# A change to a kernel

A Trainium2 kernel in raw Bass. Each change is traced through the code before it is run; then its result is given, and at the end why.

## The inputs

From the reference program:

~~~python
D_MODEL = 1024
BATCH = 1
SEQ = 512
DEPTH = 2
GRID_W = 64
CTX_LEN = 256
N_MIXERS = 2
N_RWKV = (DEPTH + N_MIXERS - 1) // N_MIXERS
N_MLA = DEPTH // N_MIXERS
NORM_EPS = 1e-6
RWKV_HEAD = 64
RWKV_HEADS = D_MODEL // RWKV_HEAD
DECAY_LORA = 64
ICLR_LORA = 64
GN_EPS = 64e-5
N_DIR = 2
MLA_HEADS = 16
QK_NOPE = 64
QK_ROPE = 32
V_HEAD = 64
Q_LORA = 384
KV_LORA = 256
MLA_GATE = MLA_HEADS * V_HEAD
MLA_IN = Q_LORA + KV_LORA + QK_ROPE + MLA_GATE
ROPE_THETA = 10000.0
Q_BLOCK = 128
HEAD_DIM = 64
BLK = 128
WINDOW = 128
EPS = 1e-6
NEG = -1e30
N_HEADS_A = 8
N_KV_A = 2
GROUP_A = N_HEADS_A // N_KV_A
N_HEADS_B = 8
N_KV_B = 2
GROUP_B = N_HEADS_B // N_KV_B
QA_W = N_HEADS_A * HEAD_DIM
KVA_W = N_KV_A * HEAD_DIM
QB_W = N_HEADS_B * HEAD_DIM
KVB_W = N_KV_B * HEAD_DIM
IN_AB = QA_W + 2 * KVA_W + QB_W + 2 * KVB_W
AB_SPLITS = (QA_W, QA_W + KVA_W, QA_W + 2 * KVA_W, QA_W + 2 * KVA_W + QB_W, QA_W + 2 * KVA_W + QB_W + KVB_W)
MIX_AB = QA_W + QB_W
N_HEADS_C = 8
N_GROUPS = 4
def setup_inputs(seed=0):
    out = dict(first_inputs(seed))
    for name, value in second_inputs(seed + 1).items():
        if name != "x":
            out[name + "_2"] = value
    return out
def setup_inputs(seed=0):
    import zlib
    import numpy as np
    out = dict(_drawn_inputs(seed))
    spreads = {}
    factors = {'norm_g': 2.991,
     'rwkv_w1': 6.669,
     'rwkv_w2': 5.363,
     'rwkv_a0': 5.872,
     'rwkv_k_a': 2.826,
     'rwkv_lnx_g': 4.849,
     'rwkv_lnx_b': 8.0,
     'mla_q_norm_g': 8.0,
     'mla_kv_norm_g': 8.0,
     'b_mod_2': 3.394,
     'norm_mix_2': 5.014,
     'qn_a_2': 8.0,
     'kn_a_2': 8.0,
     'sink_a_2': 8.0,
     'qn_b_2': 8.0,
     'kn_b_2': 8.0,
     'qn_c_2': 7.024,
     'kn_c_2': 7.927,
     'subln_c_2': 4.755,
     'b_group_2': 8.0,
     'b_expert_2': 5.936}
    for name, (base, spread) in spreads.items():
        noise = np.random.default_rng([zlib.crc32(name.encode()), seed]).standard_normal(out[name].shape)
        drawn = base * np.exp(spread * noise) if base else spread * noise
        out[name] = __import__('jax').numpy.asarray(drawn.astype(out[name].dtype))
    for name, factor in factors.items():
        out[name] = (out[name] * factor).astype(out[name].dtype)
    return out
~~~

## The kernel

This version passes the check below. Parts that the changes do not touch are left out, as marked.

~~~python
import math
import numpy as np
import concourse.bass as bass
from concourse import mybir
F32 = mybir.dt.float32
U32 = mybir.dt.uint32
ALU = mybir.AluOpType
ACT = mybir.ActivationFunctionType
AX = mybir.AxisListType
D = 1024
TX = 512
TC = 256
T = TX + TC
KT = 8
CH = 64
# ... lines 16 to 21 stand in the diff
        a = np.asarray(a, np.float32)
        full = np.zeros((128, a.shape[1]), np.float32)
        full[:a.shape[0]] = a
        cols[name] = (sum(p.shape[1] for p in parts), a.shape[1])
# ... lines 26 to 48 left out
    put("over", np.tile(96.0 * (31 - np.arange(32))[None, :], (128, 1)))
# ... lines 50 to 80 left out
    return cols, np.concatenate(parts, axis=1)
CC, CONSTS = const_table()
CTOT = CONSTS.shape[1]
class Sems:
    KEPT = ("w_landed",)
    def __init__(self, nc):
        self.nc, self.had = nc, {}
# ... lines 88 to 95 left out
class Steps:
    def __init__(self, sem, *rounds):
        self.sem = sem
        self.rounds = [{n: i for i, n in enumerate(r)} for r in rounds]
        self.base = [sum(len(r) for r in rounds[:i]) for i in range(len(rounds) + 1)]
# ... lines 101 to 103 left out
class Plan:
    def __init__(self, nc, arena, ps, I, out, scr, prm):
        self.nc, self.I, self.out, self.scr, self.prm = nc, I, out, scr, prm
        self.s = Sems(nc)
        self.arena, self.ps = arena, ps
        self.top = 0
        self.where = {}
        self.landed = {}
        self.X = self.take(KT, T)
        self.slots = [self.take(SLOT) for _ in range(2)]
        self.PRM = self.take(sum(n for _, n in prm.values()))
        self.base = ("ident", "ones", "bd", "eps", "fold")
        self.place(*self.base)
        self.MODS = [self.take(24, 2), self.take(24, 2), self.take(48, 2), self.take(48, 2)]
        self.cv = self.take(KT, 32)
        self.carried = arena[:, ARENA - T:ARENA]
    def take(self, *shape):
        n = int(np.prod(shape))
        ap = self.arena[:, self.top:self.top + n]
        self.top += n
        assert self.top <= ARENA, self.top
        if len(shape) == 1:
            return ap
        names = "abcd"[:len(shape)]
        return ap.rearrange(f"p ({' '.join(names)}) -> p {' '.join(names)}", **dict(zip(names, shape)))
# ... lines 129 to 139 left out
    def land(self, slot):
        name = f"w_landed{slot}"
        self.landed[name] = self.landed.get(name, 0) + 16
        return self.s[name], self.landed[name]
def kview(slot, kt, n):
    return slot[:, 0:kt * n].rearrange("p (k n) -> p k n", k=kt)
def kchunk(w, n0, n):
    return w.rearrange("(k p) n -> p k n", p=128)[:, :, n0:n0 + n]
# ... lines 148 to 168 left out
def root(K, act, sem, done, dst, src, scale):
    act.activation(dst, src, ACT.Ln, scale=scale, bias=K.C("eps")[:, 0:1]).then_inc(sem, 1)
    act.wait_ge(sem, done + 1)
    act.activation(dst, dst, ACT.Exp, scale=-0.5).then_inc(sem, 1)
class Sums:
    def __init__(self, K, name, SQ, rstd, n):
        self.K, self.SQ, self.rstd, self.n = K, SQ, rstd, n
        self.segs = SEGS if n == T else ((0, TX),)
        s = K.s
        self.sq, self.summed, self.rooted = s[f"{name}_sq"], s[f"{name}_summed"], s[f"{name}_rooted"]
        self.parts = KT
# ... lines 180 to 184 left out
    def pe_sum(self, pe, k):
        K, SQ = self.K, self.SQ[k % len(self.SQ)]
# ... lines 187 to 194 left out
class TokenSums(Sums):
    def __init__(self, K, name, SQ, rstd):
        super().__init__(K, name, SQ, rstd, T)
        self.parts = T // 128
# ... lines 199 to 203 left out
        K, (b, c) = self.K, divmod(t, 3)
        pe.wait_ge(self.sq, t + 1)
        mm(pe, K.ps[:, b, 128 * c:128 * c + 128], [(K.C("ones"), self.SQ[t % 2][:, k, :]) for k in range(KT)]).then_inc(self.summed, 1)
class Norm:
    def __init__(self, K, name, H, rstd, GS, g, MOD, sh, sc, sums=None, n=T):
        self.K, self.H, self.rstd, self.GS, self.sums = K, H, rstd, GS, sums
        self.g, self.MOD, self.sh, self.sc = g, MOD, sh, sc
        s = K.s
        self.gain, self.scaled, self.made = s[f"{name}_gain"], s[f"{name}_scaled"], s[f"{name}_made"]
        self.streams = ((0, 0, TX), (1, TX, TC)) if n == T else ((0, 0, TX),)
        self.ready = KT * len(self.streams)
# ... lines 215 to 218 left out
    def dve_gains(self, dve):
        GS, MOD = self.GS, self.MOD
# ... lines 221 to 248 left out
class OutProj:
    def __init__(self, K, name, w, O, MOD, gate, streams, free, first=2):
        self.K, self.w, self.O, self.MOD, self.gate, self.streams = K, w, O, MOD, gate, streams
        self.done, self.added = K.s[f"{name}_out_mm"], K.s[f"{name}_out_added"]
        self.free, self.first, self.banks = free, first, 8 - first
        self.wt = [K.land(i) for i in range(2)]
        self.total = 8 * len(streams)
# ... lines 256 to 259 left out
    def sp(self, sp):
        for c in range(2):
            sem, value = self.free[c]
            sp.wait_ge(sem, value)
            sp.dma_start(kview(self.K.slots[c], KT, 512), kchunk(self.w, c * 512, 512)).then_inc(self.wt[c][0], 16)
    def pe(self, pe, sums):
        K, i = self.K, 0
        for m in range(8):
# ... lines 268 to 271 left out
            for v, a, n in self.streams:
                if i >= self.banks:
                    pe.wait_ge(self.added, i - self.banks + 1)
                mm(pe, self.bank(i)[:, 0:n], [(w[:, k, j * 128:(j + 1) * 128], self.O[:, k, a:a + n]) for k in range(KT)]
                   ).then_inc(self.done, 1)
# ... lines 277 to 284 left out
    def dve(self, dve):
        K, i = self.K, 0
        for m in range(8):
            for v, a, n in self.streams:
                dve.wait_ge(self.done, i + 1)
# ... lines 290 to 292 left out
class Ahead:
    def __init__(self, K, srcs, free):
        self.K, self.srcs, self.free = K, srcs, free
        self.land = [K.land(i) for i in range(2)]
    def sp(self, sp):
        for i, (kt, n, src) in enumerate(self.srcs):
            sp.wait_ge(*self.free[i])
            sp.dma_start(kview(self.K.slots[i], kt, n), src).then_inc(self.land[i][0], 16)
REC_CONSTS = ("em0", "em1", "lm0", "lm1", "reset")
class RwkvIn:
    def __init__(self, K):
        self.K, self.s = K, K.s
        self.TW, self.TA = K.take(T), K.take(T)
        self.inner = K.top
        self.slots = [*K.slots, K.take(SLOT)]
# ... lines 308 to 320 left out
        self.land = [K.land(c % 3) for c in range(10)]
        self.used = [8 * (c + 1) for c in range(8)] + [66, 68]
    def over(self, e):
        s = self.s
        e.wait_ge(s["in_mm"], 68)
        e.wait_ge(s["in_evac"], 68)
        e.wait_ge(s["in_lerp"], 48)
    def sp(self, sp):
        K, s = self.K, self.s
# ... lines 330 to 335 left out
        for c in range(6):
            sp.dma_start(kview(self.modslots[c], KT, 512), kchunk(K.I["mod_w"][0], c * 512, 512)).then_inc(self.modland[c][0], 16)
        for c, (w, n0, n) in enumerate(self.chunks):
# ... lines 339 to 342 left out
            sp.dma_start(kview(self.slots[c % 3], KT, n), kchunk(w, n0, n)).then_inc(self.land[c][0], 16)
        for name in REC_CONSTS:
            sp.dma_start(K.where[name], K.const(name)).then_inc(s["rec_consts"], 16)
    def pe(self, pe):
        K, s = self.K, self.s
# ... lines 348 to 364 left out
        for c, (_, _, n) in enumerate(self.chunks):
            w = kview(self.slots[c % 3], KT, n)
            pe.wait_ge(*self.land[c])
# ... lines 368 to 377 left out
        K, s = self.K, self.s
# ... lines 379 to 405 left out
    def dve(self, dve):
        K, s = self.K, self.s
# ... lines 408 to 416 left out
        H, XX, LP = self.H, self.XX, self.LP
# ... lines 418 to 431 left out
    def pool(self, pool):
        K, s = self.K, self.s
        H, XX = self.H, self.XX
# ... lines 435 to 455 left out
class HeadPair:
    def __init__(self, K):
        self.R, self.K, self.V, self.kk = (K.take(T) for _ in range(4))
class OperandSet:
    def __init__(self, K):
        self.AR, self.EM, self.LM = (K.take(4, 2, 64) for _ in range(3))
        self.BKt = K.take(2, 4, 64)
        self.Vt = K.take(4, 64)
class Recurrence:
    BEHIND = 7
    FIRST, LAST = -34, 305
# ... lines 467 to 469 left out
    def __init__(self, K, into):
        self.K, self.s, self.into = K, K.s, into
        s = K.s
        self.TW, self.TA = into.TW, into.TA
        K.top = into.inner
# ... lines 475 to 487 left out
        self.SP, self.Us, self.Gs = ([K.take(64) for _ in range(2)] for _ in range(3))
# ... lines 489 to 565 left out
    def sp(self, sp):
        K, s = self.K, self.s
# ... lines 568 to 580 left out
        for r in range(24, 36):
            sp.dma_start(K.scr["yb"][r * 128:(r + 1) * 128].rearrange("p (c n) -> p c n", n=128),
                         K.const("zero")[:, 0:128].unsqueeze(1).broadcast_to([128, 8, 128])).then_inc(s["yb_zero"], 16)
# ... lines 584 to 611 left out
        K, s, i = self.K, self.s, 2 * w + d
        out, into = s[f"raw{d}_out"], s[f"raw{d}_in"]
# ... lines 614 to 625 left out
        K, s = self.K, self.s
# ... lines 627 to 644 left out
    def sp_mod(self, sp, c):
        w, _, n, _, _, _ = self.chunks[c]
        sp.dma_start(kview(self.K.slots[1], KT, 512), kchunk(w, n * 512, 512)).then_inc(self.modland[c][0], 16)
    def pe(self, pe):
        K, s = self.K, self.s
# ... lines 650 to 652 left out
        for t, d, u, b in self.beats():
# ... lines 654 to 670 left out
            if d == 1:
                self.pe_heads(pe, t)
                if due := self.mod_due(t):
# ... lines 674 to 678 left out
                    if step == 0:
                        pe.wait_ge(*self.modland[i])
                        mod_sums(pe, ps[:, 7, :], K.cv, kview(K.slots[1], KT, 512)).then_inc(s["mod_sums"], 1)
# ... lines 682 to 686 left out
        K, i = self.K, 2 * w + d
# ... lines 688 to 765 left out
        K, bd = self.K, self.K.C("bd")
# ... lines 767 to 792 left out
        K, s, ps = self.K, self.s, self.K.ps
# ... lines 794 to 855 left out
        K, s, ps = self.K, self.s, self.K.ps
# ... lines 857 to 893 left out
        K, s, ps = self.K, self.s, self.K.ps
# ... lines 895 to 925 left out
        K, c = self.K, (ci if d == 0 else 3 - ci)
# ... lines 927 to 952 left out
        K, inm, inv = self.K, self.inm[d], self.inv[d]
# ... lines 954 to 956 left out
    def dve_operands(self, dve, d, w, b):
        K, i, m = self.K, 2 * w + d, w // 3
# ... lines 959 to 965 left out
        if b == 0:
# ... lines 967 to 975 left out
            if d == 1:
                dve.tensor_tensor(c_, lw, c_, ALU.subtract).then_inc(up, 1)
                dve.wait_ge(up, opv.at(i, "rev"))
                dve.tensor_tensor(c4, c4, pc.unsqueeze(2).broadcast_to([128, 4, 64]), ALU.add).then_inc(up, 1)
# ... lines 980 to 1005 left out
        K, i = self.K, 2 * w + d
# ... lines 1007 to 1027 left out
    def dve_diag(self, dve, w, part):
# ... lines 1029 to 1037 left out
        for b in ((2, 4), (8,))[part]:
# ... lines 1039 to 1053 left out
            for k in range(n):
                out = corner[:, :, k, :] if b == 2 else corner[:, k, :, :]
                dve.tensor_reduce(out.unsqueeze(3), self.piece(W, b, k), AX.X, ALU.add).then_inc(dv.sem, 1)
# ... lines 1057 to 1061 left out
        K, s, ps = self.K, self.s, self.K.ps
# ... lines 1063 to 1103 left out
    def over(self, e):
        s = self.s
        e.wait_ge(self.tlv.sem, self.tlv.at(7, "out"))
        e.wait_ge(s["mod_added"], 30)
        e.wait_ge(s["yb_zero"], 192)
        e.wait_ge(s["o_stored0"], 64)
        e.wait_ge(s["o_stored1"], 64)
class RwkvOut:
    def __init__(self, K, into, rec):
        self.K, self.s, self.rec = K, K.s, rec
        K.top = into.inner
        self.O = K.take(KT, T)
        self.proj = OutProj(K, "rwkv", K.I["rwkv_w_out"], self.O, K.MODS[0], 16, ((0, 0, TX), (1, TX, TC)),
                            ((rec.opm.sem, 48), (K.s["mod_sums"], 30)))
    def sp(self, sp):
        self.proj.sp(sp)
        self.rec.over(sp)
        sp.dma_start(self.O, self.K.scr["rkvg"][4].rearrange("k p t -> p k t")).then_inc(self.s["o_landed"], 16)
# ... lines 1122 to 1129 left out
    def over(self, e):
        e.wait_ge(self.proj.added, self.proj.total)
class Heads:
    def __init__(self, K, name, jobs, width, scale, value_banks):
        self.K, self.jobs, self.scale, self.value_banks = K, jobs, scale, value_banks
        s = K.s
        self.P = [K.take(T) for _ in range(4)]
        self.PT = [K.take(6, 128) for _ in range(2)]
        self.small = [K.take(8) for _ in range(12)]
        self.width = width
        self.scored, self.turned, self.valued = s[f"{name}_scored"], s[f"{name}_turned"], s[f"{name}_valued"]
        self.max, self.expd, self.sums, self.out = s[f"{name}_max"], s[f"{name}_exp"], s[f"{name}_sums"], s[f"{name}_out"]
        self.pt0, self.pt1 = s[f"{name}_pt0"], s[f"{name}_pt1"]
        self.max_at, self.exp_at, self.sums_at = [0], [0], [0]
        for q, k, segs, masks, sink, v, kts, dst in jobs:
            copies = len(self.pieces(segs, masks)) if masks is not None else 0
            self.max_at.append(self.max_at[-1] + copies + (2 if sink is None else 3))
            self.exp_at.append(self.exp_at[-1] + (1 if sink is None else 2))
            self.sums_at.append(self.sums_at[-1] + (1 if sink is None else 2))
# ... lines 1149 to 1163 left out
        _, _, segs, masks, _, _, _, _ = self.jobs[n]
# ... lines 1165 to 1174 left out
        q, k, segs, _, _, _, _, _ = self.jobs[n]
# ... lines 1176 to 1181 left out
        K, P = self.K, self.P[n % 4]
# ... lines 1183 to 1188 left out
        _, _, _, _, _, v, kts, dst = self.jobs[n]
# ... lines 1190 to 1204 left out
        _, _, _, _, sink, _, _, _ = self.jobs[n]
        src, dst, _ = self.view(n)
# ... lines 1207 to 1214 left out
        _, _, segs, masks, sink, _, _, _ = self.jobs[n]
        src, _, _ = self.view(n)
# ... lines 1217 to 1282 left out
    def over(self, e):
        N = len(self.jobs)
        e.wait_ge(self.out, N)
        e.wait_ge(self.pt1, N)
        e.wait_ge(self.sums, self.sums_at[N])
class MlaIn:
    def __init__(self, K, before):
        self.K, self.s, self.before = K, K.s, before
        K.place("mC", "mS", "mP")
        self.GATE = K.take(KT, TX)
        self.QC, self.KC, self.KPE = K.take(3, TX), K.take(2, T), K.take(T)
        self.rstd, GS = K.take(T), K.take(KT, 2)
        self.inner = K.top
        self.slots = [*K.slots, K.take(SLOT), K.take(SLOT)]
        self.H = K.take(KT, T)
        self.sq, self.rk, self.kw = K.take(5, T), K.take(T), K.take(SLOT)
        self.sums = Sums(K, "mlan", [self.sq[:, k, :] for k in range(2)], self.rstd, T)
        self.norm = Norm(K, "mlan", self.H, self.rstd, GS, K.PR("norm_g1"), K.MODS[1], 0, 8, self.sums)
        self.chunks = [(0, 384), (384, 288), (672, 512), (1184, 512)]
        self.land = [K.land(i) for i in range(4)]
        self.land_qb = [K.land(i) for i in range(2)]
    def over(self, e):
        s = self.s
        e.wait_ge(s["mla_evac"], 17)
        e.wait_ge(s["mla_lat"], 8)
        e.wait_ge(s["mla_rope_pool"], 2)
        e.wait_ge(s["ctx2_landed"], 16)
    def sp(self, sp):
        K, s = self.K, self.s
        win = K.I["mla_w_in"]
        for c, (n0, n) in enumerate(self.chunks):
            if c < 2:
                sp.wait_ge(self.before.proj.done, 8 * (c + 1))
            else:
                self.before.over(sp)
            sp.dma_start(kview(self.slots[c], KT, n), kchunk(win, n0, n)).then_inc(self.land[c][0], 16)
# ... lines 1319 to 1323 left out
        for c in range(2):
            sp.wait_ge(s["mla_mm"], (3, 9)[c])
            sp.dma_start(kview(K.slots[c], 3, 768), kchunk(K.I["mla_w_qb"], 768 * c, 768)).then_inc(self.land_qb[c][0], 16)
# ... lines 1327 to 1337 left out
    def pe(self, pe):
        K, s, ps = self.K, self.s, self.K.ps
        groups = [(i, self.land[c] if i in (0, 3, 9, 13) else None, kview(self.slots[c], KT, self.chunks[c][1])[:, :, c0:c0 + cn], ps[0:cn, i % 5, 0:n], a, n)
                  for i, (c, c0, cn, a, n) in enumerate(self.groups())]
        for c in range(2):
            pe.wait_ge(*self.land[c])
        self.norm.pe_first(pe, [(out, w, a, n, s["mla_mm"]) for _, _, w, out, a, n in groups[0:5]])
        for i, land, w, out, a, n in groups[5:]:
            if land:
                pe.wait_ge(*land)
# ... lines 1348 to 1362 left out
        K, s, ps = self.K, self.s, self.K.ps
# ... lines 1364 to 1388 left out
        K, s, ps = self.K, self.s, self.K.ps
# ... lines 1390 to 1409 left out
        K, s = self.K, self.s
# ... lines 1411 to 1415 left out
class MlaHeads:
    def __init__(self, K, into):
        self.K, self.s, self.into = K, K.s, into
        K.top = into.inner
        self.VV, self.OT = K.take(6, D), K.take(4, D)
        self.Qs, self.Ks = [K.take(TX) for _ in range(2)], [K.take(T) for _ in range(2)]
        self.rt = K.take(TX)
        jobs = []
        for h in range(16):
            for qb in range(4):
                jobs.append((self.Qs[h % 2][0:96, qb * 128:(qb + 1) * 128], self.Ks[h % 2][0:96, :], SEGS, None, None,
                             self.VV[:, :, 64 * h:64 * h + 64], range(6), self.OT[:, qb, 64 * h:64 * h + 64]))
        self.heads = Heads(K, "mla", jobs, 64, 1.0 / math.sqrt(96), (6,))
        s = K.s
        self.mm, self.evac = s["mlah_mm"], s["mlah_evac"]
        self.O = None
# ... lines 1432 to 1439 left out
    def over(self, e):
        self.heads.over(e)
# ... lines 1442 to 1449 left out
        K, s, into, ps = self.K, self.s, self.into, self.K.ps
# ... lines 1451 to 1506 left out
        K, s, ps = self.K, self.s, self.K.ps
# ... lines 1508 to 1521 left out
        K, s = self.K, self.s
# ... lines 1523 to 1533 left out
class MlaOut:
    def __init__(self, K, into, heads):
        self.K, self.s, self.into, self.heads = K, K.s, into, heads
        self.O = K.take(KT, TX)
        self.proj = OutProj(K, "mla", K.I["mla_w_out"], self.O, K.MODS[1], 16, ((0, 0, TX),),
                            ((heads.mm, heads.mm_at(7, "q")), (heads.mm, heads.mm_at(15, "q"))), first=3)
# ... lines 1540 to 1542 left out
        K, s = self.K, self.s
# ... lines 1544 to 1552 left out
        K, s = self.K, self.s
# ... lines 1554 to 1560 left out
    def over(self, e):
        e.wait_ge(self.proj.added, self.proj.total)
class FinalNorm:
    def __init__(self, K, heads, before):
        self.K, self.s, self.heads, self.before = K, K.s, heads, before
        K.top = heads.into.inner
        self.CQ, self.SQ = K.take(KT, TC), [[K.take(TX) for _ in range(2)] for _ in range(2)]
        self.r, self.rr, self.ms = K.take(TX), K.take(TX), K.take(T)
    def pe_context(self, pe):
        K, s = self.K, self.s
# ... lines 1571 to 1573 left out
        K, s = self.K, self.s
# ... lines 1575 to 1578 left out
    def act(self, act):
        K, s = self.K, self.s
# ... lines 1581 to 1583 left out
        for k in range(KT):
            self.before.proj.wait_tile(act, k)
# ... lines 1586 to 1590 left out
        act.activation(self.r, K.ps[:, 0, :], ACT.Ln, scale=1.0 / D, bias=K.C("eps")[:, 0:1]).then_inc(rooted, 1)
# ... lines 1592 to 1597 left out
        K, s = self.K, self.s
# ... lines 1599 to 1605 left out
    def over(self, e):
        e.wait_ge(self.s["fin_vec"], 8)
        e.wait_ge(self.s["fin_rooted"], 5)
class Rope:
    def __init__(self, K, name, tiles, gains, units, tables):
        self.K, self.tiles, self.gains, self.units, self.tables = K, tiles, gains, units, tables
        self.tmp = [K.take(TX) for _ in range(2)]
        self.Z = [K.take(T) for _ in range(3)]
        self.R = [K.take(2, TX) for _ in range(2)]
        s = K.s
        self.sq, self.taken, self.summed, self.rooted = s[f"{name}_sq"], s[f"{name}_taken"], s[f"{name}_ssum"], s[f"{name}_sroot"]
        self.swapped = [s[f"{name}_swapped{i}"] for i in range(3)]
        self.cos, self.sin, self.added, self.scaled = s[f"{name}_cos"], s[f"{name}_sin"], s[f"{name}_added"], s[f"{name}_sscaled"]
        self.items = [(z, a, w) for z, tile in enumerate(tiles) for a, w in (SEGS if tile.shape[1] == T else ((0, TX),))]
# ... lines 1620 to 1643 left out
    def sp(self, sp, first=0, last=None):
# ... lines 1645 to 1652 left out
    def pool(self, pool):
        for z, tile in enumerate(self.tiles):
# ... lines 1655 to 1657 left out
            pool.tensor_tensor(tile, tile, self.tables[0][:, 0:tile.shape[1]], ALU.mult).then_inc(self.cos, 1)
    def dve_turn(self, dve, z):
        tile, Z = self.tiles[z], self.Z[z % 3][:, 0:self.tiles[z].shape[1]]
        dve.wait_ge(self.swapped[z % 3], 64 * (z // 3 + 1))
        dve.tensor_tensor(Z, Z, self.tables[1][:, 0:tile.shape[1]], ALU.mult).then_inc(self.sin, 1)
# ... lines 1663 to 1669 left out
        dve.tensor_tensor(rows, rows, self.R[u % 2][:, :, 0:w], ALU.mult).then_inc(self.scaled, 1)
    def over(self, e):
# ... lines 1672 to 1678 stand in the diff
        self.QK = [K.take(5, T) for _ in range(2)]
        self.VT = K.take(6, 2, 128)
        GS = K.take(KT, 2)
        self.inner = K.top
        tiles = [self.QK[h][:, m, :] for h in range(2) for m in range(5)]
        self.rope = Rope(K, "ab", tiles, [K.PR(("kn_" if m == 4 else "qn_") + "ab"[h])[:, 0:1] for h in range(2) for m in range(5)],
                         [t.rearrange("p (j n) -> p j n", j=2) for t in tiles], (K.C("aC"), K.C("aR")))
        self.slots = [*K.slots, K.take(SLOT), K.take(SLOT)]
        self.norm = Norm(K, "ab", K.take(KT, T), K.carried, GS, K.PR("norm_mix0"), K.MODS[2], 0, 8)
        self.land = [*ahead.land, K.land(2), K.land(3)]
    ITEMS, VALUES = 20, 12
    def sp(self, sp):
        K, s = self.K, self.s
        for c in range(2, 4):
            n = (512, 256)[c % 2]
            sp.dma_start(kview(self.slots[c], KT, n), kchunk(K.I["w_in_ab"], 768 * (c // 2) + 512 * (c % 2), n)).then_inc(self.land[c][0], 16)
# ... lines 1695 to 1697 left out
    def pe(self, pe):
        K, s, H, rope = self.K, self.s, self.norm.H, self.rope
# ... lines 1700 to 1703 left out
        pe.wait_ge(*self.land[0])
# ... lines 1705 to 1707 left out
        for i in range(4, self.ITEMS):
            _, a, n = rope.items[i]
            half, e = divmod(i, 10)
            if (half, e) in ((0, 8), (1, 0), (1, 8)):
                pe.wait_ge(*self.land[2 * half + e // 8])
# ... lines 1713 to 1728 left out
        K, s = self.K, self.s
# ... lines 1730 to 1760 left out
    def over(self, e):
        self.rope.over(e)
        e.wait_ge(self.s["ab_evac"], self.VALUES)
class AbHeads:
    SCALE = 64 ** -0.5
# ... lines 1766 to 1776 stand in the diff
        self.scored, self.turned, self.valued = s["abh_scored"], s["abh_turned"], s["abh_valued"]
        self.max, self.expd, self.normed, self.out = s["abh_max"], s["abh_exp"], s["abh_normed"], s["abh_out"]
        self.pt, self.sinks, self.sums = s["abh_pt"], s["abh_sinks"], s["abh_sums"]
        self.sink_at = [2 * sum(h == 0 for h, _, _ in self.rows[:n]) for n in range(self.N + 1)]
        self.sum_at = [sum(2 - h for h, _, _ in self.rows[:n]) for n in range(self.N + 1)]
# ... lines 1782 to 1785 left out
        half, _, qb = self.rows[n]
# ... lines 1787 to 1795 left out
        return sum(w for _, w in self.keys(n))
# ... lines 1797 to 1805 left out
        half, _, qb = self.rows[n]
        if half or qb >= 4:
            return []
        K, w = self.K, self.keys(n)[0][1]
# ... lines 1810 to 1827 left out
        K, into = self.K, self.into
# ... lines 1829 to 1858 left out
        half, m, _ = self.rows[n]
        pe.wait_ge(self.pt, 2 * n + 2)
        pe.wait_ge(self.expd, min(2 * n + 8, 2 * self.N))
        tiles, out = self.tiles(n), self.values_at(n)
# ... lines 1863 to 1879 left out
        K, ps = self.K, self.K.ps
# ... lines 1881 to 1902 left out
    def dve(self, dve):
        K = self.K
# ... lines 1905 to 1907 left out
        for what, n in self.rounds(((0, "max"), (4, "out"), (1, "norm"))):
# ... lines 1909 to 1932 left out
            else:
                dve.wait_ge(self.valued, n + 1)
                dve.tensor_copy(self.O[:, 4 * half + m, qb * 128:(qb + 1) * 128], self.values_at(n)).then_inc(self.out, 1)
    def over(self, e):
# ... lines 1937 to 1943 stand in the diff
    def pe(self, pe, sums):
        self.heads.over(pe)
        self.proj.pe(pe, sums)
    def act(self, act, sums):
        self.proj.act(act, sums)
    def dve(self, dve):
        self.proj.dve(dve)
    def over(self, e):
        e.wait_ge(self.proj.added, self.proj.total)
# ... lines 1953 to 1959 stand in the diff
        self.Qs, self.Ks, self.VV = K.take(8, TX), K.take(8, T), K.take(6, D)
        self.inner = K.top
        K.place(*self.consts)
        GS = K.take(KT, 2)
# ... lines 1964 to 1967 left out
        self.slots = [*K.slots, K.take(SLOT)]
        self.norm = Norm(K, "c", K.take(KT, T), K.carried, GS, K.PR("norm_mix1"), K.MODS[3], 0, 8)
        self.land = [*ahead.land, *(K.land(c % 3) for c in range(2, 6))]
    ITEMS, VALUES = 24, 12
    ENDS = (4, 8, 16, 24, 30, 36)
    def sp(self, sp):
        K, s = self.K, self.s
        for c in range(2, 6):
            if c >= 3:
                sp.wait_ge(s["c_mm"], self.ENDS[c - 3])
            sp.dma_start(kview(self.slots[c % 3], KT, 512), kchunk(K.I["w_in_c"], 512 * c, 512)).then_inc(self.land[c][0], 16)
# ... lines 1979 to 1987 left out
    def weights(self, pe, i, c):
        if i == (0, *self.ENDS)[c]:
            pe.wait_ge(*self.land[c])
        return kview(self.slots[c % 3], KT, 512)
    def pe(self, pe):
        K, s, H, rope = self.K, self.s, self.norm.H, self.rope
# ... lines 1994 to 2017 left out
        K, s = self.K, self.s
# ... lines 2019 to 2033 left out
        K, s, rope = self.K, self.s, self.rope
# ... lines 2035 to 2055 left out
    def over(self, e):
        self.rope.over(e)
        e.wait_ge(self.s["c_evac"], self.VALUES)
class CHeads:
    SCALE = 64 ** -0.5
    JOBS = 32
# ... lines 2062 to 2072 stand in the diff
        self.pt, self.squared = s["ch_pt"], s["ch_squared"]
    def scores_at(self, n, c):
        b = 2 * ((2 * n + c) % 3)
# ... lines 2076 to 2078 left out
    def rows(self, n):
        h, qb = divmod(n, 4)
        return self.OT[:, qb, 128 * h:128 * h + 128]
# ... lines 2082 to 2087 left out
        K, ps = self.K, self.K.ps
# ... lines 2089 to 2156 left out
                dve.tensor_scalar(self.rows(n), self.values_at(n), sm[:, 4:5], None, ALU.mult).then_inc(self.out, 1)
    def over(self, e):
        e.wait_ge(self.squared, self.JOBS)
# ... lines 2160 to 2165 stand in the diff
    def sp(self, sp):
        self.proj.sp(sp)
    def pe(self, pe, sums):
        K, s = self.K, self.s
        self.heads.over(pe)
        for i in range(8):
            qb, c = divmod(i, 2)
            pe.wait_ge(s["c_sub"], 3 + qb)
            turn4(pe, K.ps[:, i, :], [self.heads.OT[:, qb, m * 128:(m + 1) * 128] for m in range(4 * c, 4 * c + 4)], K.C("ident")
# ... lines 2175 to 2177 left out
        self.proj.pe(pe, sums)
    def act(self, act, sums):
        K, s, SS = self.K, self.s, self.heads.SS
# ... lines 2181 to 2187 left out
    def dve(self, dve):
        K, s, SS, sub = self.K, self.s, self.heads.SS, self.s["c_sub"]
# ... lines 2190 to 2194 left out
        for qb in range(4):
            rows = self.heads.OT[:, qb, :].rearrange("p (h n) -> p h n", h=8)
            dve.tensor_tensor(rows, rows, SS[:, qb, :].unsqueeze(2).broadcast_to([128, 8, 128]), ALU.mult).then_inc(sub, 1)
# ... lines 2198 to 2202 left out
    def over(self, e):
        e.wait_ge(self.proj.added, self.proj.total)
ROWS = 96
RING = 8
# ... lines 2207 to 2221 left out
class Blocks:
    def __init__(self, K, moe, tag, xs):
        self.K, self.moe, self.xs, self.n = K, moe, xs, len(xs)
        s = K.s
        self.ab, self.y, self.p = s[f"{tag}_ab"], s[f"{tag}_y"], s[f"{tag}_p"]
        self.silu, self.bt, self.sum, self.prod, self.at = (s[f"{tag}_{w}"] for w in ("silu", "bt", "sum", "prod", "at"))
        self.y0, self.y1 = s[f"{tag}_y0"], s[f"{tag}_y1"]
        self.turned, self.ht0, self.ht1 = s[f"{tag}_turned"], s[f"{tag}_ht0"], s[f"{tag}_ht1"]
        self.gathered = [s[f"{tag}_gathered{i}"] for i in range(3)]
        self.stored = [s[f"{tag}_stored{i}"] for i in range(2)]
        self.order = [(i - w // 2, w) for i in range(self.n + 1) for w in range(3) if 0 <= i - w // 2 < self.n]
        self.place = {bw: q for q, bw in enumerate(self.order)}
    def over(self, e):
        e.wait_ge(self.y, self.n)
        e.wait_ge(self.y0, 3 * self.n)
        e.wait_ge(self.y1, self.n)
        for i in range(2):
            e.wait_ge(self.stored[i], 16 * ((self.n + 1 - i) // 2))
    def weight(self, i, w):
        slot = self.moe.slots[self.place[i, w] % RING]
        return kview(slot, 8, 512) if w < 2 else kview(slot, 4, 1024)
# ... lines 2243 to 2246 left out
        K = self.K
# ... lines 2248 to 2257 left out
    def pe(self, pe):
        K, ps = self.K, self.K.ps
        self.pe_turn(pe, 0)
        for i in range(self.n + 1):
            if i < self.n:
# ... lines 2263 to 2270 left out
                strips(pe, ps[:, b, :], ps[:, b + 1, :], HT, self.weight(i, 0), self.weight(i, 1), 8).then_inc(self.ab, 1)
            if i + 1 < self.n:
                self.pe_turn(pe, i + 1)
            if i:
                AT, w2 = self.moe.AT[(i - 1) % 2], self.weight(i - 1, 2)
# ... lines 2276 to 2280 left out
                strips(pe, ps[:, 6, :], ps[:, 7, :], AT, w2[:, :, 0:512], w2[:, :, 512:1024], 4).then_inc(self.y, 1)
# ... lines 2282 to 2294 left out
        K, ps = self.K, self.K.ps
# ... lines 2296 to 2327 left out
        ps, moe = self.K.ps, self.moe
# ... lines 2329 to 2348 left out
    def pool(self, pool):
        moe = self.moe
        for i in range(self.n):
            if i >= 3:
                pool.wait_ge(self.turned, 2 * (i - 3) + 2)
            x = self.xs[i]
            pool.indirect_dma_start(out=moe.HG[i % 3][0:ROWS, :], out_offset=None, in_=self.K.scr["htok"][0:moe.nt, :],
                                    in_offset=bass.IndirectOffsetOnAxis(ap=moe.IDX[0:ROWS, x:x + 1], axis=0)).then_inc(self.gathered[i % 3], 16)
class ExpertBlocks(Blocks):
    def __init__(self, K, moe, tag):
        super().__init__(K, moe, tag, range(32))
        self.lands = [K.land(q % RING) for q in range(len(self.order))]
    def landed(self, i, w):
        return self.lands[self.place[i, w]]
    def sp(self, sp):
        I, l = self.K.I, self.moe.layer
        for q, (i, w) in enumerate(self.order):
            if q < RING:
# ... lines 2367 to 2374 stand in the diff
        self.sems = [K.s[f"{tag}_w{i}"] for i in range(RING)]
    def landed(self, i, w):
        q = self.place[i, w]
        return self.sems[q % RING], 16 * (q // RING + 1)
    def sp(self, sp):
        I, l, experts = self.K.I, self.moe.layer, {}
        for q, (i, w) in enumerate(self.order):
            if w == 0:
                experts[i] = sp.value_load(self.moe.EXI[0:1, i:i + 1].bitcast(mybir.dt.int32), min_val=0, max_val=31)
# ... lines 2384 to 2390 stand in the diff
        self.sem, self.n = sem, 0
    def __call__(self, ins):
# ... lines 2393 to 2400 stand in the diff
        self.NX = 2 * nt // ROWS
        self.NB = 32 + self.NX
        self.tag = f"moe{layer}"
        self.consts = ("tri", "eidx", "over", "jidx", "tokid", "edge", "place", "more")
# ... lines 2405 to 2410 left out
        self.DST, self.WTS, self.blk = K.take(2, tiles), K.take(2, tiles), K.take(2, tiles)
        self.DIX = K.take(2, tiles).bitcast(U32)
        self.IDX = K.take(48).bitcast(U32)
# ... lines 2414 to 2421 stand in the diff
        assert K.top <= early + 3 * D + 2 * KT * ROWS
        K.top = early
        self.HG = [K.take(D) for _ in range(3)]
# ... lines 2425 to 2427 left out
        self.YS = [K.take(D) for _ in range(2)]
        inner = K.top
        H = K.take(KT, T)
        self.HTOK = [K.take(D), K.take(D), *self.YS]
        K.top = inner
        self.slots += [K.take(SLOT), K.take(SLOT)]
        K.top = inner
        self.SQ = [K.take(KT, 128) for _ in range(2)]
        K.top = inner
# ... lines 2437 to 2446 left out
        self.experts, self.gate = s[f"{t}_experts"], s[f"{t}_gate"]
# ... lines 2448 to 2451 left out
        self.all_used = self.mixturned, 1
    def stored(self, e):
# ... lines 2454 to 2463 stand in the diff
    def over(self, e):
        e.wait_ge(self.added, 8 * self.tiles)
    def when_more(self, e, body):
        self.blocks.over(e)
        e.wait_ge(self.experts, 2)
        with e.If(e.value_load(self.EXN[0:1, 0:1].bitcast(mybir.dt.int32), min_val=0, max_val=self.NX) > 0):
            body(e)
# ... lines 2471 to 2477 stand in the diff
        self.blocks.sp(sp)
        self.when_more(sp, self.more.sp)
# ... lines 2480 to 2542 left out
    def act(self, act, after=None):
# ... lines 2544 to 2556 left out
        act.wait_ge(self.experts, 3)
# ... lines 2558 to 2566 left out
    def dve(self, dve):
# ... lines 2568 to 2576 left out
        dve.tensor_tensor(self.L, ps[:, 4, 0:36 * self.tiles].rearrange("p (t n) -> p t n", n=36),
                          K.PR(f"rb{self.layer}").unsqueeze(1).broadcast_to([128, self.tiles, 36]), ALU.add).then_inc(self.logged, 1)
# ... lines 2579 to 2677 left out
    def dve_more(self, dve):
        K, did, ove = self.K, self.chain, self.ove
        did(dve.tensor_tensor(self.cmp, bcast(ove, 16), K.C("jidx").unsqueeze(2).broadcast_to([128, 16, 32]), ALU.is_le))
        dve.tensor_copy(self.EXN.bitcast(U32), ove[:, 31:32]).then_inc(self.experts, 1)
# ... lines 2682 to 2687 left out
        dve.tensor_copy(self.EXI.bitcast(U32), self.EXF).then_inc(self.experts, 1)
    def dve_weights(self, dve):
# ... lines 2690 to 2707 left out
        dve.tensor_tensor(self.WTS[:, 1, :].unsqueeze(2), wb, t, ALU.mult).then_inc(self.experts, 1)
    def pool(self, pool):
# ... lines 2710 to 2718 left out
        for i in range(2 * tiles):
            tt, j = divmod(i, 2)
            pool.indirect_dma_start(out=self.GA[i], out_offset=None, in_=K.scr["yb"][0:self.NB * ROWS, :],
                                    in_offset=bass.IndirectOffsetOnAxis(ap=self.DIX[:, j, tt:tt + 1], axis=0)).then_inc(self.got[i], 16)
def program(nc, I, out, scr, prm):
    with nc.sbuf_tensor("arena", [128, ARENA], F32) as arena, nc.psum_tensor("ps", [128, 8, 512], F32) as ps:
        K = Plan(nc, arena, ps, I, out, scr, prm)
        mark = K.top
# ... lines 2727 to 2783 left out
            heads.pool(pool)
def second_part(K, mark):
# ... lines 2786 to 2792 stand in the diff
        @block.sync
        def _(sp):
            ab.sp(sp)
            aout.sp(sp)
# ... lines 2797 to 2799 left out
        def _(pe):
            ab.pe(pe)
            heads.pe(pe)
            aout.pe(pe, moe.sums)
# ... lines 2804 to 2811 left out
        def _(dve):
            ab.dve(dve)
            heads.dve(dve)
            aout.dve(dve)
# ... lines 2816 to 2819 left out
            ab.pool(pool)
            moe.pool(pool)
def third_part(K, mark):
# ... lines 2823 to 2829 stand in the diff
            c.sp(sp)
            cout.sp(sp)
            moe.sp(sp)
# ... lines 2833 to 2873 left out
def _layout(I):
# ... lines 2875 to 2910 left out
    out = {
# ... lines 2912 to 2928 left out
        "w_in_ab": np.ascontiguousarray(_paired(I["w_in_ab_2"][0].T).T),
        "w_out_ab": _paired(np.asarray(I["w_out_ab_2"][0]), 512),
        "w_in_c": I["w_in_c_2"][0],
        "w_out_c": I["w_out_c_2"][0],
    }
# ... lines 2934 to 2940 stand in the diff
    out = nc.dram_tensor("out_0", (D, TX), F32, kind="ExternalOutput").ap()
    scr = {
# ... lines 2943 to 2945 left out
        "htok": nc.dram_tensor("htok", (T, D), F32, kind="Internal").ap(),
        "yb": nc.dram_tensor("yb", (48 * 96, D), F32, kind="Internal").ap(),
# ... lines 2948 to 2959 left out
~~~

## The check

Each version is built for the chip and then run in the instruction-level simulator with its race detector on. The run must end, and the outputs must be finite and agree with the reference within bounds. A version can fail by a data race, a semaphore race, a deadlock, NaN or inf, wrong values, a read of memory that it has not written, or a refusal by the build. The simulator fills memory that was never written with NaN and refuses most reads of bytes that still belong to an earlier tile.

## Change 1, to the kernel above

~~~diff
--- before.py
+++ after.py
@@ -16,6 +16,7 @@
 SEGS = ((0, 384), (384, 384))
 ARENA = 53200
 SLOT = 4096
+FIRST = 20224
 def const_table():
     cols, parts = {}, []
     def put(name, a):
@@ -1672,7 +1673,7 @@
         e.wait_ge(self.scaled, len(self.units))
 class AbIn:
     def __init__(self, K, mark, ahead):
-        self.K, self.s = K, K.s
+        self.K, self.s, self.mark = K, K.s, mark
         K.top = mark
         self.consts = ("aC", "aR", "wprev", "wnext")
         K.place(*self.consts)
@@ -1766,11 +1767,12 @@
     def __init__(self, K, into):
         self.K, self.s, self.into = K, K.s, into
         K.top = into.inner
-        self.O = K.take(KT, T)
         self.P = [[K.take(T) for _ in range(2)] for _ in range(4)]
         self.PT = [[K.take(6, 128) for _ in range(2)] for _ in range(2)]
         self.small = [K.take(4, 2) for _ in range(6)]
         self.nsink = K.take(8)
+        K.top = max(K.top, into.mark + FIRST)
+        self.O = K.take(KT, T)
         self.rows = [(half, m, qb) for half in range(2) for m in range(4) for qb in range(6)]
         self.N = len(self.rows)
         s = K.s
@@ -1937,7 +1939,7 @@
         e.wait_ge(self.out, self.N)
 class AbOut:
     def __init__(self, K, into, heads):
-        self.K, self.heads = K, heads
+        self.K, self.heads, self.reads = K, heads, into.mark + FIRST
         self.proj = OutProj(K, "ab", K.I["w_out_ab"], heads.O, K.MODS[2], 16, ((0, 0, TX), (1, TX, TC)), ((K.s["ab_mm"], 32), (K.s["ab_mm"], 32)))
     def sp(self, sp):
         self.proj.sp(sp)
@@ -1953,7 +1955,7 @@
 LAM0 = 0.8 - 0.6 * math.exp(-0.3)
 class CIn:
     def __init__(self, K, mark, ahead):
-        self.K, self.s = K, K.s
+        self.K, self.s, self.mark = K, K.s, mark
         K.top = mark
         self.consts = ("aC", "aR")
         self.lam = K.take(8)
@@ -2062,11 +2064,12 @@
     def __init__(self, K, into):
         self.K, self.s, self.into = K, K.s, into
         K.top = into.inner
-        self.OT = K.take(4, D)
         self.P = [[K.take(T) for _ in range(2)] for _ in range(4)]
         self.PT = [K.take(6, 128) for _ in range(2)]
         self.small = [K.take(8) for _ in range(8)]
         self.SS, self.junk = K.take(4, 8), K.take(128)
+        K.top = max(K.top, into.mark + FIRST)
+        self.OT = K.take(4, D)
         s = K.s
         self.scored, self.turned, self.valued = s["ch_scored"], s["ch_turned"], s["ch_valued"]
         self.max, self.expd, self.mixed, self.out = s["ch_max"], s["ch_exp"], s["ch_mixed"], s["ch_out"]
@@ -2160,6 +2163,7 @@
 class COut:
     def __init__(self, K, into, heads):
         self.K, self.s, self.into, self.heads = K, K.s, into, heads
+        self.reads = into.mark + FIRST
         self.O = K.take(KT, TX)
         free = (K.s["c_mm"], 36)
         self.proj = OutProj(K, "c", K.I["w_out_c"], self.O, K.MODS[3], 16, ((0, 0, TX),), (free, free))
@@ -2367,8 +2371,8 @@
                 self.moe.slot_free(sp, q)
             else:
                 sp.wait_ge(*self.user(q))
-            name, n = (("w1", 512), ("w3", 512), ("w2", 1024))[w]
-            sp.dma_start(self.weight(i, w), kchunk(I[f"{name}_{l}"][i], 0, n)).then_inc(self.lands[q][0], 16)
+            name = ("w1", "w3", "w2")[w]
+            sp.dma_start(self.moe.slots[q % RING], I[f"{name}_{l}"][i]).then_inc(self.lands[q][0], 16)
 class MoreBlocks(Blocks):
     def __init__(self, K, moe, tag):
         super().__init__(K, moe, tag, range(32, moe.NB))
@@ -2384,7 +2388,7 @@
             if q >= RING:
                 sp.wait_ge(*self.user(q))
             name = ("w1", "w3", "w2")[w]
-            sp.dma_start(self.weight(i, w), I[f"{name}_{l}"][bass.ds(experts[i], 1), :, :].rearrange("o (k p) n -> p (o k) n", p=128)
+            sp.dma_start(self.moe.slots[q % RING].unsqueeze(1), I[f"{name}_{l}"][bass.ds(experts[i], 1), :, :].rearrange("o p n -> p o n")
                          ).then_inc(self.landed(i, w)[0], 16)
 class Chain:
     def __init__(self, sem):
@@ -2393,8 +2397,8 @@
         ins.then_inc(self.sem, 1)
         self.n += 1
 class Moe:
-    def __init__(self, K, mark, layer, before, slot_free):
-        self.K, self.s, self.layer, self.before, self.early = K, K.s, layer, before, slot_free
+    def __init__(self, K, mark, layer, heads, before, slot_free):
+        self.K, self.s, self.layer, self.heads, self.before, self.early = K, K.s, layer, heads, before, slot_free
         K.top = mark
         self.nt = nt = T if layer == 0 else TX
         self.tiles = tiles = nt // 128
@@ -2414,8 +2418,9 @@
         self.EXF, self.EXI, self.EXN = K.take(16), K.take(16), K.take(1)
         self.cmp, self.wr = K.take(16, 32), K.take(KT, 36)
         rstd, GS = K.take(T), K.take(KT, 2)
-        self.slots = [*K.slots, *(K.take(SLOT) for _ in range(4))]
-        self.GA = [self.slots[2 + i // 4][:, 1024 * (i % 4):1024 * (i % 4) + 1024] for i in range(2 * tiles)]
+        self.slots = [*(K.take(SLOT) for _ in range(4)), *K.slots]
+        assert before.reads >= K.top
+        self.GA = [self.slots[i // 4][:, 1024 * (i % 4):1024 * (i % 4) + 1024] for i in range(2 * tiles)]
         early = K.top
         self.LT = K.take(T)
         self.A1, self.A, self.S = K.take(2 * tiles, self.NB + 1), K.take(2 * tiles, self.NB), K.take(2 * tiles, ROWS)
@@ -2454,10 +2459,10 @@
         for j in range(4):
             e.wait_ge(self.hstored[j], 16 * ((self.tiles + 3 - j) // 4))
     def slot_free(self, e, i):
-        if i < 2:
-            e.wait_ge(*self.early[i])
+        if i < 4:
+            self.heads.over(e)
         elif i < 6:
-            self.before.over(e)
+            e.wait_ge(*self.early[i - 4])
         else:
             e.wait_ge(self.hevac, 2 * self.tiles)
             self.stored(e)
@@ -2471,7 +2476,7 @@
             self.more.over(e)
     def sp(self, sp):
         K, s = self.K, self.s
-        self.before.over(sp)
+        self.heads.over(sp)
         sp.dma_start(self.wr, K.I[f"router{self.layer}"].rearrange("(k p) n -> p k n", p=128)).then_inc(self.tables, 16)
         for name in self.consts:
             sp.dma_start(K.where[name], K.const(name)).then_inc(self.tables, 16)
@@ -2786,7 +2791,7 @@
     ab = AbIn(K, mark, K.ahead)
     heads = AbHeads(K, ab)
     aout = AbOut(K, ab, heads)
-    moe = Moe(K, mark, 0, aout, ((aout.proj.done, 8), (aout.proj.done, 16)))
+    moe = Moe(K, mark, 0, heads, aout, ((aout.proj.done, 8), (aout.proj.done, 16)))
     after = TokenSums(K, "end", moe.SQ, K.carried)
     K.ahead = Ahead(K, [(KT, 512, kchunk(K.I["w_in_c"], c * 512, 512)) for c in range(2)], (moe.all_used, moe.all_used))
     with K.nc.Block() as block:
@@ -2823,7 +2828,7 @@
     c = CIn(K, mark, K.ahead)
     heads = CHeads(K, c)
     cout = COut(K, c, heads)
-    moe = Moe(K, mark, 1, cout, ((cout.proj.done, 4), (cout.proj.done, 8)))
+    moe = Moe(K, mark, 1, heads, cout, ((cout.proj.done, 4), (cout.proj.done, 8)))
     with K.nc.Block() as block:
         @block.sync
         def _(sp):
@@ -2934,7 +2939,8 @@
     for l in range(2):
         out[f"router{l}"] = np.ascontiguousarray(np.concatenate([I["w_group_2"][l], I["w_expert_2"][l]], axis=1))
         for n in ("w1", "w3", "w2"):
-            out[f"{n}_{l}"] = I[f"{n}_2"][l]
+            w = np.asarray(I[f"{n}_2"][l])
+            out[f"{n}_{l}"] = np.ascontiguousarray(w.reshape(32, -1, 128, w.shape[2]).transpose(0, 2, 1, 3)).reshape(32, 128, SLOT)
     return cols, out
 def build(nc, arrays, prm):
     I = {n: nc.dram_tensor(f"in_{n}", a.shape, F32, kind="ExternalInput").ap() for n, a in arrays.items()}
~~~

### Trace

1. The hunks, in order.
- `FIRST = 20224` is a new constant, in fp32 columns above `mark`.
- `AbIn` and `CIn` keep `self.mark`.
- `AbHeads.O` and `CHeads.OT` move behind P, PT and the small tiles, to at least `mark + FIRST`.
- `AbOut` and `COut` gain `reads = mark + FIRST`.
- `ExpertBlocks.sp` and `MoreBlocks.sp` load a whole slot from a host-rearranged `[32, 128, 4096]` array.
- `Moe` takes `heads`. Its `slots` order becomes four taken slots, then `K.slots`, then the two later ones. `GA` moves to slots 0 to 2.
- `slot_free` uses `heads.over` for 0 to 3 and `early` for 4 and 5. `Moe.sp` waits for `heads.over` in place of `before.over`.
- Both `Moe` calls pass `heads`, and the host layout of w1, w3 and w2 changes.

2. Host layout. w1 `[32,1024,512]` becomes `(32,8,128,512)`, transposed to `(32,128,8,512)` and flattened to 4096 per partition. `weight` reads `kview(slot, 8, 512)`, which is `p (k n)` with k outer, so element `[p,k,n]` is source row `k*128+p`. That equals the old `kchunk`. w2 gives `(32,4,128,1024)`, matching `kview(slot, 4, 1024)`. In `MoreBlocks`, `[128,1,4096]` meets `[1,128,4096]` rearranged to `p o n`, so the shapes agree. Values are unchanged here.

3. Does the moved `O` lie above what Moe now writes early? Early writes are `wr`, the constants and slots 0 to 3, all taken before `assert before.reads >= K.top`. `K.top = max(K.top, into.mark + FIRST)` puts `O` and `OT` at or above that bound. The assertion's right side cannot be summed, since lines 2405 to 2410 and several widths are left out. It is a build-time check and nothing printed contradicts it.

4. Does `COut` still read something below the bound? `COut.dve` reads `SS` after the heads. In `CHeads`, `inner` is at least mark + 8 + 4096 + 6144 + 6144 = 16392. P adds 8 x 768 = 6144, giving 22536, and PT and `small` follow. `SS` therefore starts beyond 20224 and is not reached. `COut.O` follows `OT`, higher still. `lam` sits at `mark`, but its use belongs to the heads' mixing, ahead of the squares counted by `squared`. This one is closed by `e.wait_ge(self.squared, self.JOBS)`, as far as the printed lines go.

5. Are the heads' buffers dead at `heads.over`? For Ab it waits `self.out` at N = 48. The last `tensor_copy` into `O` waits `valued`, and that PE step waits `pt` and `expd`. Scores, exponentials and transposes all precede the last `out`, and Q, K and V have been read. The weights may overwrite P and QK then.

6. `K.slots`: slots 4 and 5 of Moe are `K.slots[0]` and `[1]`, gated by `early[i - 4]`, which is `proj.done` 8 and 16 in Ab (m = 0..3 with two streams is 8) and 4 and 8 in C. Those counts match each weight half's last matmul. The data in these slots is safe.

7. Which semaphore does each slot load raise? `self.lands = [K.land(q % RING) for q in range(len(self.order))]` is unchanged, and `land(slot)` returns `w_landed{slot}` with a running total. So q = 0 raises `w_landed0` and q = 1 raises `w_landed1`. `OutProj` has `self.wt = [K.land(i) for i in range(2)]`: its two weight loads raise the same `w_landed0` and `w_landed1`. Before the change, Moe slot 0 was `K.slots[0]`, so name and buffer went together. Now Moe slot 0 is a different buffer, while the name is still shared.

8. What orders the two increments? Let v be OutProj's value on `w_landed0`; q = 0 then has v + 16. On SP in the second part, `aout.sp` waits `ab_mm` 32 and issues the OutProj load (`.then_inc(self.wt[c][0], 16)`). Then `moe.sp` does `self.heads.over(sp)`, the router and constant loads, and `blocks.sp`. For q = 0 that calls `slot_free(sp, 0)`, which is `heads.over` again, and issues the load with +16 on `w_landed0`. SP never waits for `w_landed0 >= v` or for anything derived from it before this load.

9. Where is v consumed? On PE, `AbOut.pe` does `heads.over(pe)` and then `proj.pe`. The exact wait is in lines 268 to 271, left out, but OutProj's matmuls need `wt`, and PE reaches `proj.pe` only after `heads.over`. Thus PE's wait for v and SP's issue of q = 0 are both released by the same `out >= 48`, with no edge between them. Formerly q = 0 waited `early[0]`, that is `proj.done >= 8`, which follows PE's wait; the new `slot_free` removes that wait for q = 0 and q = 1.

10. Could order on the SP queue close it? The Trainium skill's DMA page says completion is not FIFO per issuing engine, and that when two DMAs in flight share one semaphore, the later one's early engine completions can fill the earlier one's count. PE's wait for v could be met partly by q = 0's increments while part of `K.slots[0]` has not landed. In practice OutProj's load was issued long before, so the values would probably come out right, but no recorded order guarantees it.

11. Is q = 1 alike? `w_landed1` receives OutProj's second half and q = 1's load. PE waits for the former only for the second half's weights, presumably near m = 4, so the window is wider: q = 1 may well be issued and landing while PE is still on m = 0..3. Names 2 and 3 were last used by `AbIn` (`K.land(2), K.land(3)`), and PE consumed them before the heads, so they are ordered.

12. The third part repeats it: `CIn` uses `c % 3`, and `COut`'s OutProj uses `w_landed0` and `w_landed1` with `free = c_mm 36`. Moe layer 1 again starts q = 0 and q = 1 after `heads.over` only.

13. Remaining places. `GA` in slots 0 to 2 no longer neighbours `K.slots`, which `Ahead` refills on `mixturned` 1, so those do not meet. SP waits for heads, then `early`, then `hevac`; no cycle appears, because OutProj does not depend on `moe.sp`. Moe tiles above the bound, such as `SQ`, cannot be placed exactly from the printed lines. By estimate, `HG`, the missing tiles and `YS` put `SQ` about 9000 above `early`, past Ab's `O`.

14. Weighing. Layout, shapes and placement hold on the printed lines. The slots were renumbered but the semaphores were not, and the wait that separated OutProj's `w_landed0`/`w_landed1` from the first expert loads is gone. This lack of order holds on every schedule, since it is a missing edge. The forecast is a semaphore race on `w_landed0` or `w_landed1`, first in the second part.

Verdict before the run: it fails with a semaphore race (chance of passing: 13 in 100).

### Result

The version failed with a semaphore race.

~~~text
SemaphoreRace: SP (I-21487) increments semaphore 106:w_landed0 from 192 to 208 and is not ordered after PE (I-23785)'s wait for it >= 192, which can be met by SP (I-21473) (incremented it to 192) and also by this update: on hardware the wait may pass after either.
~~~

## Trying a fix

Steps 7 to 9: I-21473 is OutProj's half (192), I-21487 the expert load q = 0 (208), and I-23785 PE's wait for 192. Names must follow buffers again: 0 and 1 for `K.slots`, now ring places 4 and 5. That mends q = 1 and the third part too.

~~~diff
--- before.py
+++ after.py
@@ -2362,5 +2362,5 @@
     def __init__(self, K, moe, tag):
         super().__init__(K, moe, tag, range(32))
-        self.lands = [K.land(q % RING) for q in range(len(self.order))]
+        self.lands = [K.land((2, 3, 4, 5, 0, 1, 6, 7)[q % RING]) for q in range(len(self.order))]
     def landed(self, i, w):
         return self.lands[self.place[i, w]]
~~~

Loads 4 and 5 raise `w_landed0` and `w_landed1` after `early`, which follows PE's waits for OutProj's halves. Loads 0 to 3 raise names 2 to 5; the printed earlier waits on 2 and 3 precede `heads.over`. Each name still serves one ring place, in issue order, so the running totals stay right. The remaining risk is a data race behind this one, from weights landing during OutProj or from the moved `O`; placement makes that unlikely. Chance of passing: 87 in 100.

The patched version failed with a data race.

~~~text
RaceCondition: Single-core race (core 0)
READ(arena) without proper synchronization with prior op WRITE(arena) that updates moe1_tables to 32, but this READ only waited on moe1_tables >= 0 since its last clear or decrement (64 increments before that are not counted). The prior op is SDMA packets on HWDGE queue of SP (qSPDynamicHW) engines 0,1,2,3,4,5,6,7,8,9,10,11,12,13,14,15 (#795 on engine 0).
Prior Instruction I-32935 :  SP DMACopy out=[dt.float32@arena_set+15728:[[53200, 128], [1, 128]]] in=[dt.float32@in_consts_set+1800:[[7258, 128], [1, 128]]] queue=qSPDynamicHW mode=Copy oob_is_err=True cce_op=AluOpType.bypass single_packet=False ant_dge_precooked=True  update:S[moe1_tables]+=16
[cut]
~~~

### A second try, on top of the first

The `w_landed0` fault is gone; a data race that it hid shows, and the printed message is cut before the reader. I-32935 raises `moe1_tables` to 32: after `wr`, it is the first constant, `tri`, 128 columns from arena column 15728. The reader waited for no `moe1_tables`, so it is likely an older user of those columns. `Moe` and `CIn` both start at `mark`, where `CIn` puts `lam`. Step 4 ended its life with the heads; but `COut` keeps `self.into`, used on no printed line after `__init__`, so a left-out line likely reads `lam` after the heads. Change 1 made `Moe.sp` load after `heads.over` instead of `before.over`. `lam` must leave the early region; delaying the loads again would undo the change.

~~~diff
--- before.py
+++ after.py
@@ -1959,5 +1959,5 @@
         K.top = mark
         self.consts = ("aC", "aR")
-        self.lam = K.take(8)
+        self.lam = K.arena[:, ARENA - T - 8:ARENA - T]
         self.Qs, self.Ks, self.VV = K.take(8, TX), K.take(8, T), K.take(6, D)
         self.inner = K.top
~~~

The eight columns just below `carried` lie above `reads`, so `Moe`'s early loads miss them. If `mark` is 15728, the printed takes of `CIn` end near 49280, and `lam` starts at 52424; `COut.O` ends lower. Risks are a large left-out take, or that the cut reader uses something other than `lam`. `inner` falls by eight columns, and `reads` stays fixed. Chance of passing: 80 in 100.

The patched version passed the check.

The pass bears out both causes. With `lam` moved, `tri` still lands over the first columns of `Qs`, and no race remains, so the late reader used `lam`; that reading had guessed at left-out lines. The fix cures both faults and keeps the early loads. Each "must" in the tries is stricter than the rules below: another order for the expert loads' increments, or a wait of `tri`'s load on the late reader of `lam`, would also satisfy them. Which left-out line reads `lam` stays unknown. The patched version was not run on a chip.

## Why change 1 failed

Two rules decide the case, both from the messages. A wait must not be open to a later increment that is ordered neither after the wait nor after the increments that the wait counted. Before change 1, `self.before.over(sp)` at the head of `Moe.sp` gave that order to every expert load, and `early[0]` and `early[1]` gave it to loads 0 and 1 once more: each count of `proj.done` implied that PE's wait for that weight half had passed, and `proj.added` follows `proj.done`. Change 1 took both waits from loads 0 and 1.

The second rule is that a write into reused columns must be ordered after their last reader. For `lam` that reader runs after `heads.over`, so the end of the heads does not free its columns. `before.over`, which waits for all of OutProj's adds, had covered it.

On a chip. The Trainium skill's DMA page says that two in-flight DMAs on one semaphore can fill each other's count. OutProj's load is issued long before the heads end, so actual harm from the first fault is unsettled and not run.

The trace in hindsight. The forecast of the first failure was right; steps 7 to 9 decided it. The value 192 is in the second part: layer 0's experts alone add 12 x 16 = 192 to each name, so the third part's values lie higher.

Step 4 is false in "its use belongs to the heads' mixing, ahead of the squares" and in "This one is closed": `lam` is also read after the heads, as the second race and its repair show. Its sums hold (16392, 22536). Of step 14's "Layout, shapes and placement hold", the placement falls with it, since an early load reached columns still in use.

Step 13's "`GA` in slots 0 to 2 no longer neighbours `K.slots`" describes no move in memory: the old `slots[2 + i // 4]` and the new `slots[i // 4]` name the same three taken buffers. The wait that step 9 left to hidden lines is confirmed by the first message. The races of steps 11 and 12 were not shown by any run; the renaming covers both.

To carry over. When buffers in a ring are renumbered or a load's gate is weakened, check which semaphore name each load still raises, and whether the removed wait was what ordered that increment after another engine's earlier wait on it, or after the increments which that wait counts. Check also every tile under the earlier load for a reader that runs after the new gate.
